# A change to a kernel

A Trainium2 kernel in raw Bass. Each change is traced through the code before it is run; then its result is given, and at the end why.

## The inputs

From the reference program:

~~~python
D_MODEL = 1024
BATCH = 1
SEQ = 256
DEPTH = 2
CTX_LEN = 256
GRID_W = 64
HEAD_DIM = 64
D_CONV = 256
CONV_W = 3
H_NA = 6
WIN_R_MAX = 8
WIN_C = 16
H_Q = 6
H_KV = 2
WINDOW = 128
BLK_Q = 128
ROPE_BASE = 10000.0
D_NA = H_NA * HEAD_DIM
D_SW = H_Q * HEAD_DIM
D_KV = H_KV * HEAD_DIM
D_MIX = D_CONV + D_NA + D_SW
N_BRANCH = 3
IN_COLS = 3 * D_CONV + 3 * D_NA + D_SW + 2 * D_KV + N_BRANCH * D_MODEL
N_GROUPS = 4
EXP_PER_GROUP = 8
N_EXPERTS = N_GROUPS * EXP_PER_GROUP
TOP_K = 2
D_EXPERT = 256
MOE_BLK = 256
EPS = 1e-6
NEG_INF = -1e30
kernel_name = "hybrid_conv_natten_swa_hmoe_dit"
_drawn_inputs = setup_inputs
def setup_inputs(seed: int = 0) -> dict:
    key = jax.random.key(seed)
    ks = jax.random.split(key, 26)
    f32 = jnp.float32
    def nrm(k, shape, scale):
        return jax.random.normal(k, shape, f32) * scale
    w_branch = jnp.concatenate([
        nrm(ks[12], (DEPTH, D_CONV, D_MODEL), D_CONV ** -0.5),
        nrm(ks[13], (DEPTH, D_NA, D_MODEL), D_NA ** -0.5),
        nrm(ks[14], (DEPTH, D_SW, D_MODEL), D_SW ** -0.5)], axis=1)
    return {
        "x": nrm(ks[0], (BATCH, SEQ, D_MODEL), 1.0),
        "c": nrm(ks[1], (BATCH, D_MODEL), 1.0),
        "ctx": nrm(ks[2], (BATCH, CTX_LEN, D_MODEL), 1.0),
        "c_ctx": nrm(ks[3], (D_MODEL,), 1.0),
        "w_mod": nrm(ks[4], (DEPTH, D_MODEL, 6 * D_MODEL), 0.5 * D_MODEL ** -0.5),
        "b_mod": nrm(ks[5], (DEPTH, 6 * D_MODEL), 0.02),
        "g_attn": 1.0 + nrm(ks[6], (DEPTH, D_MODEL), 0.05),
        "g_ffn": 1.0 + nrm(ks[7], (DEPTH, D_MODEL), 0.05),
        "w_in": nrm(ks[8], (DEPTH, D_MODEL, IN_COLS), D_MODEL ** -0.5),
        "conv_w": nrm(ks[9], (DEPTH, CONV_W, D_CONV), CONV_W ** -0.5),
        "rpb": nrm(ks[10], (DEPTH, H_NA, 2 * WIN_R_MAX - 1, 2 * WIN_C - 1), 0.1),
        "sinks": nrm(ks[11], (DEPTH, H_Q), 0.5),
        "w_branch": w_branch,
        "w_o": nrm(ks[15], (DEPTH, D_MODEL, D_MODEL), D_MODEL ** -0.5),
        "w_rg": nrm(ks[16], (DEPTH, D_MODEL, N_GROUPS), D_MODEL ** -0.5),
        "b_rg": nrm(ks[17], (DEPTH, N_GROUPS), 0.01),
        "w_re": nrm(ks[18], (DEPTH, D_MODEL, N_EXPERTS), D_MODEL ** -0.5),
        "b_re": nrm(ks[19], (DEPTH, N_EXPERTS), 0.01),
        "w_e_gate": nrm(ks[20], (DEPTH, N_EXPERTS, D_MODEL, D_EXPERT), D_MODEL ** -0.5),
        "w_e_up": nrm(ks[21], (DEPTH, N_EXPERTS, D_MODEL, D_EXPERT), D_MODEL ** -0.5),
        "w_e_down": nrm(ks[22], (DEPTH, N_EXPERTS, D_EXPERT, D_MODEL), D_EXPERT ** -0.5),
        "g_final": 1.0 + nrm(ks[23], (D_MODEL,), 0.05),
    }
def setup_inputs(seed=0):
    import zlib
    import numpy as np
    out = dict(_drawn_inputs(seed))
    spreads = {}
    factors = {'rpb': 23.741, 'sinks': 40.637, 'b_rg': 28.707, 'b_re': 7.946}
    for name, (base, spread) in spreads.items():
        noise = np.random.default_rng([zlib.crc32(name.encode()), seed]).standard_normal(out[name].shape)
        drawn = base * np.exp(spread * noise) if base else spread * noise
        out[name] = __import__('jax').numpy.asarray(drawn.astype(out[name].dtype))
    for name, factor in factors.items():
        out[name] = (out[name] * factor).astype(out[name].dtype)
    return out
~~~

## The kernel

This version passes the check below. Parts that the changes do not touch are left out, as marked.

~~~python
from contextlib import ExitStack
import numpy as np
import concourse.bass as bass
from concourse import mybir
P = 128
D = 1024
KD = D // P
SEQ, CTX, DEPTH = 256, 256, 2
NTOK = SEQ + CTX
GRID_W, HD, D_CONV, CONV_W = 64, 64, 256, 3
H_NA, WIN_R_MAX, WIN_C = 6, 8, 16
H_Q, H_KV, WINDOW = 6, 2, 128
# ... lines 13 to 29 left out
CW = 256
SLOTS = 6
NPAIR = NE // 2
# ... lines 33 to 37 left out
NQUAD = NPAIR // 2
# ... lines 39 to 54 left out
CONST_COLS = dict(ident=P, upper=P, ones=P, rot=P, flip=P, cos=SEQ, sin=SEQ, mask_na=GRID_W,
                  mask_win=2 * SEQ, iota=NE, iota_q=SEQ, slot0=NE, thr=NBK - 1, in_half=1, row_out=NPAIR)
def constants():
    p = np.arange(P)
    c = {"ident": np.eye(P), "ones": np.ones((P, P)),
# ... lines 60 to 98 left out
def weight_stream():
    out = []
    for l in range(DEPTH):
        if l == 0:
            out += [("mod", 0, 4 * sec + j) for _, sec in MODS[:2] for j in range(4)]
# ... lines 104 to 152 left out
BRANCH_OF = [b for b, ks in enumerate(BRANCH) for _ in ks]
# ... lines 154 to 171 left out
N_ACT_OUT = sum(by_act(o) for o in range(N_OUT))
N_DVE_OUT = N_OUT - N_ACT_OUT
def out_count(l, o):
    mine = by_act(o)
    n = sum(by_act(q) == mine for q in range(o + 1))
    return mine, n + l * (N_ACT_OUT if mine else N_DVE_OUT)
def last_out(l, c):
    return l * N_OUT + 1 + max(o for o, x in enumerate(OUTS[l]) if x[0] in ("chan", "val") and x[1] == c)
def steps(l):
    heads = [("na", h) for h in range(H_NA)] + [("win", g * 3 + h) for h in range(H_Q // H_KV) for g in range(H_KV)]
    return [(family, h, on_ctx) for on_ctx in ((False, True) if l < DEPTH - 1 else (False,)) for family, h in heads]
STEPS = [steps(l) for l in range(DEPTH)]
STEP0 = [0, len(STEPS[0])]
QT = [4, 2]
QN = [q * P for q in QT]
QT0 = [0, 4]
def lat_steps(l, s):
    return sum(not x[2] for k in range(l) for x in STEPS[k]) + sum(not x[2] for x in STEPS[l][:s + 1])
def width(l, s):
# ... lines 191 to 196 stand in the diff
    ctx = ExitStack()
    with ctx:
        def sb(name, shape, dt=F32):
            return ctx.enter_context(nc.sbuf_tensor(name, shape, dt))
        def rounded(name, shape):
            with nc.sbuf_tensor(name + "_r", shape, F32R) as view:
                pass
            return view, sb(name, shape)
        def sem(name):
            return ctx.enter_context(nc.semaphore(name))
        yd = nc.dram_tensor("expert_rows", (ROWS_D, D), F32, kind="Internal").ap()
        mod_rows = nc.dram_tensor("mod_rows", (DEPTH, 6, 2, D), F32, kind="Internal").ap()
        consts = sb("consts", [P, sum(CONST_COLS.values())])
        at, C = 0, {}
        for name, n in CONST_COLS.items():
            C[name] = consts[:, at:at + n]
            at += n
        ident = C["ident"]
        ring = sb("ring", [P, SLOTS, KD * CW])
        X = sb("X", [P, 4, D])
        h_hi, h_hi_f = rounded("h_hi", [P, KD, NTOK])
        h_lo, h_lo_f = rounded("h_lo", [P, KD, NTOK])
        w_hi_r, w_hi_f = rounded("w_hi", [P, AHEAD * KU * CW])
        w_lo_r, w_lo_f = rounded("w_lo", [P, AHEAD * KU * CW])
        w_hi, w_lo = (w[:, :].rearrange("p (a k n) -> p a k n", a=AHEAD, k=KU) for w in (w_hi_r, w_lo_r))
        arena_r, arena = rounded("arena", [P, 20, 512])
        modr = sb("modr", [P, DEPTH, 6, CW])
        gate_t = sb("gate_t", [P, 2, D])
# ... lines 225 to 230 left out
        g_rows = sb("g_rows", [P, DEPTH, CW])
# ... lines 232 to 276 left out
        spare = [[tile(8, 2), tile(10, 2)], [w_hi_f[:, :], w_lo_f[:, :]], [X[:, 2, :], X[:, 3, :]]]
        spare += [[h[:, 4 + 2 * k:6 + 2 * k, :].rearrange("p a b -> p (a b)") for k in range(2)] for h in (h_hi_f, h_lo_f)]
        mod_flat = modr[:, :, :, :].rearrange("p l a n -> p (l a n)")
        spare += [[mod_flat[:, k * D:(k + 1) * D] for k in range(2)], [gate_t[:, 1, :], tile(14, 2)],
                  [consts[:, 3 * P:3 * P + D], mod_flat[:, 2 * D:3 * D]]]
# ... lines 282 to 287 left out
        S = [att[:, 1032 * b:1032 * b + 1032].rearrange("p (t c) -> p t c", t=2) for b in range(3)]
# ... lines 289 to 306 left out
        upd = [att[:, 3072:3328], att[:, 3328:3584], att[:, 3584:3840], att[:, 3840:4096]]
        banks = ctx.enter_context(nc.psum_tensor("banks", [P, 8, 512], F32))
# ... lines 309 to 314 left out
        row_out = {key: sem(f"row_out{key[0]}_{key[1]}") for key in ((0, 2), (0, 5), (1, 2), (1, 5))}
# ... lines 316 to 330 left out
        spare_late_in = sem("spare_late_in")
# ... lines 332 to 368 left out
        p_turned = sem("p_turned")
        pt_dve = sem("pt_dve")
        pt_act = sem("pt_act")
        pv_done = sem("pv_done")
        o_ready = sem("o_ready")
        gate_done = sem("gate_done")
        branch_done = sem("branch_done")
        sig_ready = sem("sig_ready")
        gated = sem("gated")
        y_hi_ready = sem("y_hi_ready")
        y_lo_ready = sem("y_lo_ready")
        m_ready = sem("m_ready")
        m_pair = sem("m_pair")
        m_last = sem("m_last")
# ... lines 383 to 388 stand in the diff
        lgT_done = sem("lgT_done")
        lgT_out = sem("lgT_out")
        lgT_out_dve = sem("lgT_out_dve")
        lg_done = sem("lg_done")
        router_exp_in = sem("router_exp_in")
        router_exp = sem("router_exp")
        pick_ready = sem("pick_ready")
        rank_done = sem("rank_done")
        slots_ready = sem("slots_ready")
        meta_ready = sem("meta_ready")
        wts_ready = sem("wts_ready")
        yd_zero = sem("yd_zero")
        th_hi_ready = sem("th_hi_ready")
        th_lo_ready = sem("th_lo_ready")
# ... lines 403 to 423 left out
        got_in = [[sem(f"got_in{c}_{tt}") for tt in range(4)] for c in range(2)]
# ... lines 425 to 438 left out
        def chunk(key):
            return ring[:, AT[key] % SLOTS, :].rearrange("p (k n) -> p k n", n=CW)
        def mod_chunk(key):
            return ring[:, AT[key] % SLOTS, :].rearrange("p (k n) -> p k n", n=D)
# ... lines 443 to 450 left out
        COL_BANK = {(0, 1): (7, 0), (0, 0): (7, 0), (1, 1): (6, 0), (1, 0): (6, 2 * KD)}
# ... lines 452 to 460 left out
        Q0 = [0, NQUAD]
        ZEROED = 16 * ROWS_D // P
        def unit_read(u):
# ... lines 464 to 472 left out
            return wo_done, 4 * QT0[l] + QT[l] * (c + 1)
# ... lines 474 to 484 left out
        def out_place(l, what, c, arg):
            if what == "val":
                return vals[:, arg, (c - 6) * CW:(c - 5) * CW], CW
# ... lines 488 to 511 left out
        def _(sp):
# ... lines 513 to 520 left out
            def load(j, i=None, e=None):
# ... lines 522 to 526 left out
                if kind == "mod":
                    sec, j2 = divmod(c, 4)
                    src = t["w_mod"][l].rearrange("(p k) n -> p k n", k=KD)[:, 2 * j2:2 * j2 + 2, sec * D:(sec + 1) * D]
                    sp.dma_start(mod_chunk(STREAM[j]), src).then_inc(done, 16)
                elif kind in ("in", "gate"):
                    src = t["w_in"][l].rearrange("(p k) n -> p k n", k=KD)
                    if kind == "gate":
                        n, b = divmod(c, 3)
                        a = COL_G + b * D + n * CW
                        parts = [(0, a, CW)]
                    elif c <= 5:
                        parts = [(0, c * CW, CW)]
                    elif c == 6:
                        parts = [(0, COL_NV, CW)]
                    elif c == 7:
                        parts = [(0, COL_NV + CW, P), (P, COL_WV, P)]
# ... lines 543 to 550 left out
                elif kind == "branch":
                    w = t["w_branch"][l][:, c * CW:(c + 1) * CW]
# ... lines 553 to 558 left out
                elif kind == "wo":
                    src = t["w_o"][l].rearrange("(k p) n -> p k n", p=P)[:, :, c * CW:(c + 1) * CW]
# ... lines 561 to 565 left out
            def load_spare(l, b):
# ... lines 567 to 571 left out
                elif b == 2:
                    sp.wait_ge(upd_ready, 4 * QT[0])
                elif b == 5:
                    sp.wait_ge(col_ready, 4)
                elif b == 6:
                    sp.wait_ge(y_gated, QT0[1])
                    sp.wait_ge(th_lo_ready, QT0[1] + QT[1])
                else:
                    sp.wait_ge(wo_done, 4 * (QT0[l] + QT[l]))
# ... lines 581 to 602 left out
            for tt in range(4):
                rows = t["x" if tt < 2 else "ctx"][0]
                sp.dma_start(X[:, tt, :], rows[tt % 2 * P:(tt % 2 + 1) * P, :]).then_inc(x_in[tt], 16)
            j = 0
            for l in range(DEPTH):
# ... lines 608 to 614 left out
                while j < first:
# ... lines 616 to 633 left out
                    if j == AT[("in", 0, 2)]:
                        sp.dma_start(consts[:, P:], t["consts"][:, P:]).then_inc(consts_in, 16)
# ... lines 636 to 648 left out
        def _(pool):
# ... lines 650 to 674 left out
            def zero_rows():
                zero = att[:, 0:D]
# ... lines 677 to 693 left out
            def merge(l):
# ... lines 695 to 700 left out
                for pair in range(4):
                    for half in range(2):
                        pool.wait_ge(gated, 24 * l + 6 * pair + 2 + half + 1)
                        ins = pool.tensor_tensor(mT[:, 2 * pair + half, 0:n], sig[half][:, 0:n], sig[2 + half][:, 0:n], ALU.add)
                        if pair == 3:
                            ins.then_inc(m_pair, 1)
                            continue
                        ins.then_inc(pool_seq, 1)
                        seq[0] += 1
                    for half in range(2 if pair < 3 else 0):
                        pool.wait_ge(pool_seq, seq[0] - 1 + half)
                        pool.wait_ge(gated, 24 * l + 6 * pair + 4 + half + 1)
                        m = mT[:, 2 * pair + half, 0:n]
                        pool.tensor_tensor(m, m, sig[4 + half][:, 0:n], ALU.add).then_inc(m_ready, 1)
            def residual(l):
# ... lines 716 to 721 stand in the diff
            def store_rows(l):
                pool.wait_ge(yd_zero, ZEROED)
                pool.wait_ge(row_list_ready, l + 1)
                for p in range(NPAIR - 1):
                    n = E0[l] + p
                    pool.wait_ge(y_out, n + 1)
                    pool.indirect_dma_start(
                        out=yd, out_offset=bass.IndirectOffsetOnAxis(ap=rows_u[:, p:p + 1], axis=0),
                        in_=y_sb[n % 2], in_offset=None, bounds_check=ROWS_D - 1, oob_is_err=False)\
                        .then_inc(y_stored[n % 2], 16)
                    if l == 0 and p == SPARE[0][2] // 2:
                        rows_in(0, 5, gate_bc, gate_f_in[0])
            def combine(l):
# ... lines 735 to 750 left out
            for l in range(DEPTH):
                conv(l)
                rows_out(l, 2)
                if l:
                    pool.wait_ge(y_gated, QT0[1])
# ... lines 756 to 767 left out
        def _(pe):
            mm, turn = nc.tensor.matmul, nc.tensor.transpose
            def mod(l, sec, j2):
# ... lines 771 to 777 left out
                for k in (0, 1):
                    for q in range(4):
                        ins = mm(banks[32 * q:32 * q + 32, mod_bank(l, sec), 0:CW], cond32[:, 2 * j2 + k, :],
                                 w[:, k, q * CW:(q + 1) * CW], start=j2 == 0 and k == 0, stop=j2 == 3 and k == 1)
                ins.then_inc(mod_done, 1)
            def turn_h(l):
                pe.wait_ge(f_col_ready, 2 * (l + 1))
                for tt in range(QT[l]):
                    pe.wait_ge(f_x_dve, QT0[l] + tt + 1)
                    pe.wait_ge(f_x_act, QT0[l] + tt + 1)
                    s, b = divmod(tt, 2)
                    for k in range(KD):
                        if l == 0 and tt == 2 and k == 6:
                            pe.wait_ge(mod_out, MOD_AT[(0, 5)] + 1)
                        at = (k % 2) * SEQ + b * P
                        rows = htok[:, tt, k * P:(k + 1) * P] if l else htok[:, tt, k::KD]
# ... lines 794 to 799 stand in the diff
                    pe.wait_ge(mod_out, MOD_AT[(l, sec)] + 1)
                    for k in range(KD):
                        for j in range(4):
                            ins = mm(banks[32 * j:32 * j + 32, bank, 2 * k:2 * k + 2], modr[:, l, sec, k::KD],
                                     ident[:, 32 * j:32 * j + 2], start=True, stop=True)
                    ins.then_inc(f_cols_done, 1)
            def columns(l, sec):
                bank, at = COL_BANK[(l, sec)]
                pe.wait_ge(mod_out, MOD_AT[(l, sec)] + 1)
                for k in range(KD):
                    for j in range(4):
                        ins = mm(banks[32 * j:32 * j + 32, bank, at + 2 * k:at + 2 * k + 2], modr[:, l, sec, k::KD],
                                 ident[:, 32 * j:32 * j + 2], start=True, stop=True)
                ins.then_inc(cols_done, 1)
            def turn_xn(l, tt, ks):
                pe.wait_ge(xn_dve, 4 * l + tt + 1)
                pe.wait_ge(xn_act, 4 * l + tt + 1)
                s, b = divmod(tt, 2)
                if l and b == 0:
                    pe.wait_ge(y_gated, tt + 2)
                for k in ks:
                    at = (k % 2) * SEQ + b * P
                    ins = turn(banks[:, k // 2 * 2 + s, at:at + P], xn[tt][:, k::KD], ident)
                    if b and k % 2:
                        ins.then_inc(h_turned, 1)
            def split_units(key, outs, sides, done, rows=None, halfway=None):
                for q in range(UNITS):
# ... lines 827 to 830 left out
                    for out_ap, where in outs:
                        for kk in range(KU):
                            k = q * KU + kk
                            for p_, (a, b) in enumerate(sides(u % AHEAD, kk, k, where)):
                                ins = mm(out_ap, a, b, start=k == 0 and p_ == 0, stop=k == KD - 1 and p_ == 2)
# ... lines 836 to 850 left out
            def project(l):
                def bank(o):
# ... lines 853 to 858 left out
                for c in IN_ORDER:
                    mine = [(o, arg) for o, (what, ch, arg) in enumerate(OUTS[l]) if what in ("chan", "val") and ch == c]
                    if c in IN_TILES:
                        ns = {half: NTOK if tn >= T_NK else QN[l] for _, (half, tn) in mine}
                        split_units(("in", l, c), [(bank(o)[:, 0:ns[half]], half) for o, (half, _) in mine],
                                    chan_sides(ns), proj_done, (h_lo_ready, KD * l) if c == 0 else None)
                    else:
                        split_units(("in", l, c), [(bank(o)[:, 0:CW], tt) for o, tt in mine], val_sides, proj_done,
                                    halfway=(lambda: first_scores(l)) if c == IN_ORDER[-1] else None)
                    if c == 9:
                        pe.wait_ge(consts_in, 16)
                        pe.wait_ge(rev_in, 16 * 2 * H_NA * (l + 1))
                        for h in range(H_NA):
                            mm(bank(BIAS0 + h)[:, 0:6 * GRID_W], C["flip"], rev[:, h * 384:(h + 1) * 384],
                               start=True, stop=True).then_inc(proj_done, 1)
                    if c == 6:
                        for r in range(4):
# ... lines 876 to 880 left out
                            mm(bank(ROPE0 + r)[:, 0:SEQ], C["rot"], arena[:, tn, 0:SEQ], start=True, stop=True)\
# ... lines 882 to 894 left out
            def scores(l, s, part):
# ... lines 896 to 905 left out
                for b in range(2):
                    for e in range(2):
                        family, h, _ = STEPS[l][s + e]
                        tn, p0 = q_place(family, h)
                        kt = T_NK + h // 2 if family == "na" else T_WK
                        ins = mm(banks[:, 2 * e + part, b * SEQ:(b + 1) * SEQ],
# ... lines 912 to 915 left out
            def turn_p(l, s):
# ... lines 917 to 922 left out
                for b in range(2):
                    for q in range(2 if on_ctx else 4):
                        ins = turn(banks[:, 4 + b, q * P:(q + 1) * P], S[s % 3][:, b, q * P:(q + 1) * P], ident)
                ins.then_inc(p_turned, 1)
            def attend(l, s):
# ... lines 928 to 933 left out
                for q in range(n):
                    for e in range(2):
                        family, h, _ = STEPS[l][s + e]
                        v0 = h * HD if family == "na" else D_NA + (h // 3) * HD
                        ins = mm(banks[HD * e:HD * e + HD, O_BANK, 0:2 * P], vals[:, t0 + q, v0:v0 + HD], PT[e][:, q, :],
# ... lines 939 to 962 left out
            def merge(l):
                n = QN[l]
                def bank(pair, r):
                    q = 12 * pair + r
                    if q >= 8:
                        pr, rr = divmod(q - 8, 12)
# ... lines 969 to 973 left out
                for pair in range(4):
                    for b in range(3):
                        split_units(("gate", l, 3 * pair + b), [(bank(pair, 2 * b + half), half) for half in range(2)],
# ... lines 977 to 980 left out
                    for k in range(KD):
                        u = UNIT0[("branch", l, pair)] + k
                        b = BRANCH_OF[k]
                        if k == BRANCH[b][0]:
                            outs = [bank(pair, 6 + 2 * b + half) for half in range(2)]
# ... lines 986 to 988 left out
                        for half in range(2):
                            wh, wl = (w[:, u % AHEAD, 0, half * P:(half + 1) * P] for w in (w_hi, w_lo))
                            for p_, (wt, y) in enumerate(((wh, yh), (wh, yl), (wl, yh))):
                                ins = mm(outs[half], wt, y, start=k == BRANCH[b][0] and p_ == 0,
# ... lines 993 to 997 left out
            def out_proj(l):
                for c in range(4):
                    outs = []
                    for tt in range(QT[l]):
                        r = c * QT[l] + tt
                        if r >= 8:
                            pe.wait_ge(upd_ready, 4 * QT0[l] + r - 7)
                        outs.append((banks[:, r % 8, 0:CW], tt))
                    split_units(("wo", l, c), outs, val_sides, wo_done, (m_lo_ready, 8 * l) if c == 0 else None)
            def route(l):
                n = QN[l]
                done = 4 if l == 0 else 8
                for r, k in enumerate(HT_ORDER):
                    if r < 2:
                        pe.wait_ge(hT_act, done + 2)
                        pe.wait_ge(hT_dve, done + 2)
                    else:
                        pe.wait_ge(hT_dve if r % 2 else hT_act, done + r // 2 + 1)
# ... lines 1016 to 1021 stand in the diff
                    for half in range(2):
                        ins = mm(banks[:, 2, tt * NR:(tt + 1) * NR], lgT[half][:, tt * P:(tt + 1) * P], ident[0:NR, 0:NR],
                                 start=half == 0, stop=half == 1)
                ins.then_inc(lg_done, 1)
            def turn_rows(tiles):
                for tt in tiles:
                    if tt >= 2:
                        pe.wait_ge(th_hi_ready, tt - 1)
                    for k in range(KD):
                        ins = turn(banks[:, ROW_BANKS[tt][k // 4], k % 4 * P:(k % 4 + 1) * P], hT[k][:, tt * P:(tt + 1) * P], ident)
                    ins.then_inc(h_rows, 1)
            def ranks(l):
                pe.wait_ge(pick_ready, l + 1)
                nt = QT[l]
                pairs = both[:, 0:nt, :].rearrange("p t e -> p (t e)")
                mm(banks[:, 1, 0:nt * NE], C["upper"], pairs, start=True, stop=nt == 1)
                for u in range(1, nt):
                    ins = mm(banks[:, 1, u * NE:nt * NE], C["ones"], pairs[:, 0:(nt - u) * NE], start=False, stop=u == nt - 1)
                ins.then_inc(rank_done, 1)
                for u in range(nt):
                    ins = mm(banks[:, 2, 8 * NE:9 * NE], C["ones"], both[:, u, :], start=u == 0, stop=u == nt - 1)
# ... lines 1043 to 1045 left out
            def pick_x(l, picked, k, out):
                for tt in range(QT[l]):
                    for h in (th_hi, th_lo):
                        ins = mm(out, h[:, tt, k * P:(k + 1) * P], picked[:, tt, :],
                                 start=tt == 0 and h is th_hi, stop=tt == QT[l] - 1 and h is th_lo)
                return ins
            def widen(x, bank, ws):
                for k in range(KD):
                    for e, w in enumerate(ws):
                        ins = mm(banks[e * CAP:(e + 1) * CAP, bank, 0:DE], x[:, k, e * CAP:(e + 1) * CAP],
                                 w[:, k * DE:(k + 1) * DE], start=k == 0, stop=k == KD - 1)
                return ins
            def turn_hid(b, n):
                for k in range(2):
                    ins = turn(banks[:, H_BANK, k * P:k * P + n], hid[b][0:n, k::2], ident[0:n, 0:n])
                return ins
            def down(rows, ws, first_half=None):
                for half in range(2):
                    for k in range(2):
                        for e, w in enumerate(ws):
                            ins = mm(banks[e * CAP:(e + 1) * CAP, Y_BANK + half, :], rows[:, k, e * CAP:(e + 1) * CAP],
# ... lines 1067 to 1082 left out
            def step_x(l, d, q, i=None):
                n = Q0[l] + d
                if q == 0:
                    pe.wait_ge(sel_ready, lin(i, n - l, PPI // 2))
                if 4 * n + q >= 2:
                    pe.wait_ge(xeT_ready, lin(i, 4 * n + q - 1, 2 * PPI))
                for kk in range(2):
                    ins = pick_x(l, sel[n % 2], 2 * q + kk, banks[:, X_BANK + q % 2, kk * SEQ:(kk + 1) * SEQ])
                ins.then_inc(xe_turned, 1)
            def first_x(l):
# ... lines 1093 to 1097 left out
                for tt in range(nt):
                    pe.wait_ge(th_hi_ready, QT0[l] + tt + 1)
                    pe.wait_ge(sel_first, QT0[l] + tt + 1)
                    for k in (0, 1, 2, 3, 4, 5, 7, 6):
# ... lines 1102 to 1104 left out
                        mm(banks[:, k, 0:SEQ], th_hi[:, tt, k * P:(k + 1) * P], picked[:, tt, :], start=tt == 0, stop=False)
                for tt in range(nt):
                    pe.wait_ge(th_lo_ready, QT0[l] + tt + 1)
                    for k in range(KD):
                        ins = mm(banks[:, k, 0:SEQ], th_lo[:, tt, k * P:(k + 1) * P], picked[:, tt, :], start=False, stop=tt == nt - 1)
# ... lines 1110 to 1133 left out
            def step_d(l, p, i=None):
                n = E0[l] + p
                ws = []
                for e in (2 * p, 2 * p + 1):
# ... lines 1138 to 1144 left out
                    else:
                        landed(pe, ("ed", l, e), i)
                        w = slot_of(("ed", l, e))
                        ws.append([w[:, 0:D], w[:, D:2 * D]])
# ... lines 1149 to 1152 left out
            def turn_own(l):
                pe.wait_ge(own_ready, l + 1)
                for tt in range(QT[l]):
                    ins = turn(banks[:, X_BANK, tt * P:(tt + 1) * P], own[0][:, tt, :], ident)
                ins.then_inc(own_turned, 1)
            def own_sums(l):
                n = E0[l] + NPAIR - 1
                pe.wait_ge(own_t_ready, l + 1)
                for tt in range(QT[l]):
                    at = SUM_BANKS[tt]
                    if l == 0:
# ... lines 1164 to 1169 left out
                        for half in range(2):
                            mm(banks[:, at, :][:, half, :], ident, got[tt][0][:, half * 512:half * 512 + 512], start=True, stop=False)
                    for half in range(2):
# ... lines 1173 to 1176 left out
                        ins = mm(banks[:, at, :][:, half, :], own_t[:, tt * P:(tt + 1) * P], y_sb[n % 2][:, half * 512:half * 512 + 512],
                                 start=l > 0, stop=True)
                    ins.then_inc(own_sum_done, 1)
            def pair_step(l, p, i=None):
                d = p // 2 + 1
                ahead = p % 2 == 0 and d < NQUAD
                step_h(l, p, i)
                if p == CHECKED:
                    step_d(l, p)
                    turn_own(l)
                    if l == 0:
                        columns(1, 1)
                        columns(1, 0)
                    step_gu(l, p + 1)
                    return
                if ahead:
                    step_x(l, d, 0, i)
# ... lines 1194 to 1202 stand in the diff
                for p in range(2):
                    pair_step(l, p)
                with pe.Fori(0, LOOPED) as i:
                    for p in range(2, 2 + PPI):
                        pair_step(l, p, i)
                for p in range(TAIL, NPAIR):
                    if p == CHECKED:
                        spill(l)
                    pair_step(l, p)
                own_sums(l)
            def spill(l):
                pe.wait_ge(meta_ready, l + 1)
                n_spill = pe.value_load(meta[0:1, 0:1], min_val=0, max_val=SPILL[l])
                with pe.If(n_spill > 0):
                    pe.wait_ge(y_out, E0[l] + CHECKED)
                    pe.wait_ge(hid_ready, E0[l] + CHECKED + 1)
                    with pe.Fori(0, SPILL[l]) as b:
                        with pe.If(b < n_spill):
# ... lines 1221 to 1234 left out
                            down(spill_h, [[spill_d[:, 0:D], spill_d[:, D:2 * D]]]).then_inc(step, 1)
                    pe.wait_ge(step, n_spill * 12 + 2)
                    hold()
            for l in range(DEPTH):
# ... lines 1239 to 1246 left out
                    pe.wait_ge(col_ready, 1)
                    for j2 in range(4):
                        mod(0, 0, j2)
                    columns(0, 0)
                    pe.wait_ge(col_ready, 2)
                    for tt in (2, 3):
                        turn_xn(0, tt, (KD - 2, KD - 1))
                else:
                    pe.wait_ge(col_ready, 4)
                    for tt in range(4):
                        turn_xn(1, tt, range(KD))
                project(l)
                attention(l)
# ... lines 1260 to 1265 stand in the diff
                        mod(0, 5, j2)
                turn_h(l)
                route(l)
                if l == 0:
                    turn_rows((0, 1))
                for k, sec in MOD_ROUTE[l][1 - l:2 - l]:
# ... lines 1272 to 1278 stand in the diff
                        mod(k, sec, j2)
                experts(l)
        @block.scalar
        def _(act):
            seq = [0]
            fn = nc.scalar.activation
            def load_g():
                act.dma_start(g_bc, t["g_final"].partition_broadcast(P)).then_inc(g_in, 16)
            act.dma_start(cond[:, 0, :], t["c"][0].rearrange("(p k) -> p k", k=KD)).then_inc(cond_in, 16)
            act.dma_start(cond[:, 1, :], t["c_ctx"].rearrange("(p k) -> p k", k=KD)).then_inc(cond_in, 16)
            act.dma_start(consts[:, 0:P], t["consts"][:, 0:P]).then_inc(ident_in, 16)
            act.dma_start(g_col[:, :, :], t["g_attn"].rearrange("l (p k) -> p l k", k=KD)).then_inc(g_col_in, 16)
            act.wait_ge(cond_in, 32)
            fn(cond_s[:, :, :], cond[:, :, :], ACT.Silu).then_inc(cond_act, 1)
            def root_table():
# ... lines 1294 to 1300 stand in the diff
                m = 2 * l + 1
                act.wait_ge(ms_ready, MS0[m] + 1)
                fn(stat[:, 8:12], stat[:, 4:8], ACT.Sqrt).then_inc(std_ready, 1)
                act.wait_ge(f_rstd_ready, l + 1)
                for tt in range(QT[l]):
                    r = stat[:, 12 + tt:13 + tt]
                    if l:
                        ins = fn(htok[:, tt, :].rearrange("p (k s) -> p k s", k=KD)[:, :, 64:P],
                                 X[:, tt, 512:D].rearrange("p (s k) -> p k s", k=KD), ACT.Copy, scale=r)
                    else:
                        ins = fn(htok[:, tt, 640:D], X[:, tt, 640:D], ACT.Copy, scale=r)
                    ins.then_inc(f_x_act, 1)
                act.wait_ge(f_col_ready, 2 * (l + 1))
                for s in range(QT[l] // 2):
# ... lines 1315 to 1318 left out
            def square(l, tt):
# ... lines 1320 to 1323 left out
                fn(got[tt][0] if l else htok[:, tt, :], X[:, tt, :], ACT.Square, accum_out=stat[:, tt:tt + 1])\
                    .then_inc(sq_done, 1)
            def scale_x(l, tt):
# ... lines 1327 to 1329 left out
                fn(xn[tt][:, 512:D], X[:, tt, 512:D], ACT.Copy, scale=stat[:, 12 + tt:13 + tt]).then_inc(xn_act, 1)
# ... lines 1331 to 1408 left out
            def gates(l):
                n = QN[l]
                fn(stat[:, 17:18], ident[:, 0:1], ACT.Sigmoid)
# ... lines 1412 to 1452 left out
            def route(l):
                nt = QT[l]
                if l:
                    act.wait_ge(wo_done, 4 * (QT0[l] + nt))
                    for tt in range(nt):
                        act.wait_ge(f_x_act, QT0[l] + tt + 1)
                        act.wait_ge(f_x_dve, QT0[l] + tt + 1)
# ... lines 1460 to 1488 left out
            def take_last(l):
# ... lines 1490 to 1495 left out
                fn(y_sb[b][:, 512:D], banks[:, Y_BANK + 1, :], ACT.Copy).then_inc(y_out, 1)
# ... lines 1497 to 1588 left out
            for tt in range(2):
                act.wait_ge(x_moe, QT0[1] + tt + 1)
                fn(htok[:, tt, :], X[:, tt, :], ACT.Square, accum_out=stat[:, tt:tt + 1]).then_inc(sq_done, 1)
# ... lines 1592 to 1601 left out
        def _(dve):
# ... lines 1603 to 1612 left out
            def mod_add(l, sec):
# ... lines 1614 to 1618 left out
                ins = v.tensor_tensor(dst, banks[:, mod_bank(l, sec), 0:CW], dst, ALU.add)
# ... lines 1620 to 1624 left out
            def mean_square(l, tt):
                dve.wait_ge(sq_done, 4 * l + tt + 1)
                v.tensor_scalar(stat[:, 4 + tt:5 + tt], stat[:, tt:tt + 1], 1.0 / D, EPS, ALU.mult, ALU.add)\
                    .then_inc(ms_ready, 1)
            def scale_x(l, tt):
# ... lines 1630 to 1633 left out
                v.tensor_scalar(xn[tt][:, 0:512], X[:, tt, 0:512], r, None, ALU.mult).then_inc(xn_dve, 1)
            def columns(l, sec):
                bank, at = COL_BANK[(l, sec)]
                turned = banks[:, bank, at:at + 2 * KD].rearrange("p (k s) -> p k s", s=2)
# ... lines 1638 to 1669 left out
            def ffn_norm(l):
                m, nt = 2 * l + 1, QT[l]
                dve.wait_ge(f_sq_done, 4 * (QT0[l] + nt))
                link(v.tensor_reduce(stat[:, 0:nt], sq[:, 0:4 * nt].rearrange("p (t c) -> p t c", c=4), AX.X, ALU.add))
                v.tensor_scalar(stat[:, 4:8], stat[:, 0:4], 1.0 / D, EPS, ALU.mult, ALU.add).then_inc(ms_ready, 1)
                dve.wait_ge(std_ready, MS0[m] + 1)
                v.reciprocal(stat[:, 12:16], stat[:, 8:12]).then_inc(f_rstd_ready, 1)
                for n, (dst, bank) in enumerate(((f_mul, 0), (f_add, 1))):
                    dve.wait_ge(f_cols_done, 2 * l + n + 1)
                    v.tensor_copy(dst[:, :, :], banks[:, bank, 0:2 * KD].rearrange("p (k s) -> p k s", s=2))\
                        .then_inc(f_col_ready, 1)
                dve.wait_ge(f_rstd_ready, l + 1)
                for tt in range(nt):
                    r = stat[:, 12 + tt:13 + tt]
                    if l:
                        ins = v.tensor_scalar(htok[:, tt, :].rearrange("p (k s) -> p k s", k=KD)[:, :, 0:64],
                                              X[:, tt, 0:512].rearrange("p (s k) -> p k s", k=KD), r, None, ALU.mult)
                    else:
                        ins = v.tensor_scalar(htok[:, tt, 0:640], X[:, tt, 0:640], r, None, ALU.mult)
# ... lines 1689 to 1697 left out
            def rest_rows(l, tiles):
                for tt in tiles:
                    dve.wait_ge(th_hi_ready, QT0[l] + tt + 1)
# ... lines 1701 to 1748 left out
            def attention(l, first, last):
# ... lines 1750 to 1752 left out
                for s in range(first, last):
# ... lines 1754 to 1795 left out
                    if s < n:
# ... lines 1797 to 1799 left out
                        v.tensor_reduce(negmax[:, s % 3, :], buf[:, :, 0:w], AX.X, ALU.max, negate=True)\
# ... lines 1801 to 1854 left out
                split_w(("wo", l, 0), 3)
                for half in range(2):
                    product(4 + half)
                    m = mT[:, 6 + half, 0:n]
                    dve.wait_ge(m_pair, 2 * l + half + 1)
                    dve.wait_ge(gated, 24 * l + 18 + 4 + half + 1)
                    v.tensor_tensor(m, m, sig[4 + half][:, 0:n], ALU.add).then_inc(m_last, 1)
                merged_lo(6)
                merged_lo(7)
            def residual(l):
                dve.wait_ge(gate_a_in, 16 * (2 + l))
                for c in range(4):
                    split_ahead(split_w, ("wo", l, c), ("wo", l, c + 1) if c < 3 else None)
                    for tt in range(QT[l]):
# ... lines 1869 to 1877 stand in the diff
                v.tensor_copy(lgT[1][:, 0:QN[l]], banks[64:64 + NR, 0, 0:QN[l]]).then_inc(lgT_out_dve, 1)
                link(v.memset(g8[:, :, :], NEG))
                dve.wait_ge(lg_done, l + 1)
                link(v.tensor_tensor(lg[:, 0:nt, :], banks[:, 2, 0:nt * NR].rearrange("p (t n) -> p t n", t=nt),
                                     b_router[:, :].unsqueeze(1).to_broadcast([P, nt, NR]), ALU.add))
                link(v.tensor_copy(g8[:, 0:nt, 0:NG], lg[:, 0:nt, 0:NG]))
                for tt in range(nt):
                    ins = v.max(top_g[:, tt, :], g8[:, tt, :])
                link(ins)
                for tt in range(nt):
                    ins = v.max_index(idx_g[:, tt, :], top_g[:, tt, :], g8[:, tt, :])
                link(ins)
                v.tensor_tensor(g8[:, 0:nt, :], g8[:, 0:nt, :], top_g[:, 0:nt, 0:1].to_broadcast([P, nt, 8]),
                                ALU.subtract).then_inc(router_exp_in, 1)
# ... lines 1892 to 1917 left out
            def weights(l):
                nt = QT[l]
                dve.wait_ge(router_exp, 2 * l + 2)
                link(v.tensor_reduce(rt[:, 4:4 + nt], g8[:, 0:nt, :], AX.X, ALU.add))
# ... lines 1922 to 1929 left out
            def own_rows(l):
                nt = QT[l]
                dve.wait_ge(wts_ready, l + 1)
                link(v.tensor_scalar(last_slot[:, :, 0:nt], slots_f[:, :, 0:nt], -float(LAST0), None, ALU.add))
                for c in range(2):
                    for tt in range(nt):
                        ins = v.tensor_scalar(own[c][:, tt, :], C["iota_q"][:, 0:P], last_slot[:, c, tt:tt + 1],
                                              wts[:, c, tt:tt + 1], ALU.is_equal, ALU.mult)
                link(ins)
                v.tensor_tensor(own[0][:, 0:nt, :], own[0][:, 0:nt, :], own[1][:, 0:nt, :], ALU.add).then_inc(own_ready, 1)
# ... lines 1940 to 1948 left out
            def select(l, d, i=None):
                n = Q0[l] + d
                slots = sel_slot[:, :, 0:QT[l]]
                if d == 0:
                    v.tensor_copy(slots, slots_f[:, :, 0:QT[l]]).then_inc(sel_slot_ready, 1)
                    dve.wait_ge(sel_slot_ready, n + 1)
                    for tt in range(QT[l]):
                        link(v.tensor_scalar(sel_one[:, tt, :], C["iota_q"][:, 0:SEQ], sel_slot[:, 1, tt:tt + 1], None, ALU.is_equal))
                        v.scalar_tensor_tensor(sel[n % 2][:, tt, :], C["iota_q"][:, 0:SEQ], sel_slot[:, 0, tt:tt + 1],
                                               sel_one[:, tt, :], ALU.is_equal, ALU.add).then_inc(sel_first, 1)
                    return
                else:
                    ins = v.tensor_scalar(slots, slots, -float(SEQ), None, ALU.add)
                ins.then_inc(sel_slot_ready, 1)
                dve.wait_ge(sel_slot_ready, lin(i, n + 1, PPI // 2))
                equal(l, sel_one, SEQ).then_inc(sel_one_ready, 1)
                if n >= 2:
                    dve.wait_ge(xe_turned, lin(i, 4 * (n - 1), 2 * PPI))
                dve.wait_ge(sel_one_ready, lin(i, n - l, PPI // 2))
                either(l, sel[n % 2], sel_one, SEQ).then_inc(sel_ready, 1)
            def place(l, later):
                nt = QT[l]
                ge = rt[:, 56:56 + 2 * nt].rearrange("p (c t) -> p c t", c=2)
                def picked(dst, table):
                    link(v.tensor_tensor(prod[:, 0, 0:nt, :], pick[:, 0, 0:nt, :], table, ALU.mult))
                    link(v.tensor_tensor(prod[:, 1, 0:nt, :], pick[:, 1, 0:nt, :], table, ALU.mult))
                    link(v.tensor_reduce(dst, prod[:, :, 0:nt, :], AX.X, ALU.add))
# ... lines 1976 to 1978 left out
                if not later:
# ... lines 1980 to 1989 left out
                    select(l, 0)
# ... lines 1991 to 1996 left out
                link(v.tensor_reduce(nx, over, AX.X, ALU.add))
# ... lines 1998 to 2018 left out
            def spill_plan(l):
# ... lines 2020 to 2023 left out
                for half in range(2):
# ... lines 2025 to 2029 left out
                    link(v.tensor_reduce(own[:, 1 + half * hb:1 + (half + 1) * hb], cc, AX.X, ALU.add))
# ... lines 2031 to 2033 left out
            def take_xT(l, d, q, i=None):
                n = Q0[l] + d
                if q == 0 and n >= 2:
                    dve.wait_ge(e_up_done, lin(i, 2 * n - 2, PPI))
                dve.wait_ge(xe_turned, lin(i, 4 * n + q + 1, 2 * PPI))
                if d == 0:
                    at = [banks[:, 2 * q + kk, 0:SEQ] for kk in range(2)]
                else:
                    at = [banks[:, X_BANK + q % 2, kk * SEQ:(kk + 1) * SEQ] for kk in range(2)]
                if l == 0 and d == 0:
                    ins = v.tensor_copy(xeT[n % 2][:, 2 * q, :], at[0])
                elif l == 0:
                    ins = v.tensor_copy(xeT[n % 2][:, 2 * q:2 * q + 2, :],
                                        banks[:, X_BANK + q % 2, :].rearrange("p (k s) -> p k s", k=2))
                else:
                    for kk in range(1 if d == 0 else 2):
                        k = 2 * q + kk
                        ins = v.tensor_scalar(xeT[n % 2][:, k, :], at[kk],
                                              f_mul[:, k, 0:1], f_add[:, k, 0:1], ALU.mult, ALU.add)
                ins.then_inc(xeT_ready, 1)
# ... lines 2054 to 2067 left out
            def take_y(p, i=None):
                n = E0[1] + p
                b = n % 2
                dve.wait_ge(y_stored[b], lin(i, stores(n, b), 16 * PPI // 2))
                if p == NPAIR - 1:
                    dve.wait_ge(y_half, 2)
                    v.tensor_tensor(y_sb[b][:, 0:512], banks[:, Y_BANK, :], gate_bc[0][:, 0:512], ALU.mult).then_inc(y_half_out, 1)
                    dve.wait_ge(down_done, n + 1)
                    v.tensor_tensor(y_sb[b][:, 512:D], banks[:, Y_BANK + 1, :], gate_bc[0][:, 512:D], ALU.mult).then_inc(y_out, 1)
                    return
                dve.wait_ge(down_done, lin(i, n + 1, PPI))
                v.tensor_tensor(y_sb[b], banks[:, Y_BANK:Y_BANK + 2, :].rearrange("p a b -> p (a b)"), gate_bc[0], ALU.mult)\
                    .then_inc(y_out, 1)
            def pair_step(l, p, i=None):
                d = p // 2 + 1
# ... lines 2083 to 2089 stand in the diff
                        columns(1, 1)
                        columns(1, 0)
                    take_hid(l, p + 1)
                    return
                if ahead:
                    take_xT(l, d, 0, i)
# ... lines 2096 to 2107 stand in the diff
                select(l, 1)
                take_hid(l, 0)
                if l:
                    dve.wait_ge(gate_f_in[1], 16)
                pair_step(l, 0)
                place(l, True)
                row_list(l)
                pair_step(l, 1)
                weights(l)
                spill_plan(l)
                with dve.Fori(0, LOOPED) as i:
                    for p in range(2, 2 + PPI):
                        pair_step(l, p, i)
# ... lines 2121 to 2126 stand in the diff
                step = spill_step[l]
                slots = sel_slot[:, :, 0:QT[l]]
                link(v.tensor_scalar(slots, slots_f[:, :, 0:QT[l]], -float(MAIN), None, ALU.add))
                with dve.If(n_spill > 0):
                    with dve.Fori(0, SPILL[l]) as b:
                        with dve.If(b < n_spill):
                            dve.wait_ge(step, b * 12 + 1)
                            equal(l, sel_spill_one, CAP).then_inc(step, 1)
                            dve.wait_ge(step, b * 12 + 2)
                            either(l, sel_spill, sel_spill_one, CAP).then_inc(step, 1)
                            dve.wait_ge(step, b * 12 + 4)
                            v.tensor_scalar(slots, slots, -float(CAP), None, ALU.add).then_inc(step, 1)
                            if l == 0:
                                ins = v.tensor_copy(xeT[0][:, :, 0:CAP], banks[:, X_BANK:X_BANK + 2, :]
# ... lines 2141 to 2159 left out
            def gathered_row(tt, c):
                x = X[:, tt, :]
                dve.wait_ge(got_in[c][tt], 32)
                link(v.scalar_tensor_tensor(x, got[tt][c], wts_got[:, c, tt:tt + 1], x, ALU.mult, ALU.add))
            def final_scale(tt):
                dve.wait_ge(std_ready, MS0[4] + tt + 1)
                link(v.reciprocal(stat[:, 12 + tt:13 + tt], stat[:, 8 + tt:9 + tt]))
                for at in ((slice(0, D),), (slice(0, 512), slice(512, D)))[tt]:
                    v.scalar_tensor_tensor(htok[:, tt, at], X[:, tt, at], stat[:, 12 + tt:13 + tt], g_bc[:, at],
# ... lines 2169 to 2185 left out
            def add_own(l, tt):
                x = X[:, tt, :]
                halves = [(slice(512 * half, 512 * half + 512), banks[:, SUM_BANKS[tt], :][:, half, :]) for half in range(2)]
                dve.wait_ge(own_sum_done, QT0[l] + tt + 1)
# ... lines 2190 to 2204 left out
            for l in range(DEPTH):
# ... lines 2206 to 2227 left out
                if l:
                    continue
# ... lines 2230 to 2248 left out
def kernel(**inputs):
# ... lines 2250 to 2255 left out
    given["consts"] = constants()
# ... lines 2257 to 2259 left out
    out = nc.dram_tensor("out", (1, SEQ, D), F32, kind="ExternalOutput").ap()
    program(nc, t, out)
    return run_bass_kernel_spmd(nc, [arrays], core_ids=[0]).results[0]["out"]
~~~

## The check

Each version is built for the chip and then run in the instruction-level simulator with its race detector on. The run must end, and the outputs must be finite and agree with the reference within bounds. A version can fail by a data race, a semaphore race, a deadlock, NaN or inf, wrong values, a read of memory that it has not written, or a refusal by the build. The simulator fills memory that was never written with NaN and refuses most reads of bytes that still belong to an earlier tile.

## Change 1, to the kernel above

~~~diff
--- before.py
+++ after.py
@@ -191,6 +191,11 @@
     family, _, on_ctx = STEPS[l][s]
     return (CTX if on_ctx else NTOK) + (family == "win")
 SMALL = 16 * 6
+def by_dve(l, c, tt):
+    return c == 3 and tt % 2 == 1
+def x_adds(l, c, tt):
+    before = sum(not by_dve(k, q, t) for k in range(l) for q in range(4) for t in range(QT[k]))
+    return before + sum(not by_dve(l, q, t) for q in range(4) for t in range(QT[l]) if (q, t) <= (c, tt))
 def lin(i, first, per):
     return first if i is None else i * per + first
 def program(nc, t, out):
@@ -383,6 +388,7 @@
         wo_done = sem("wo_done")
         upd_ready = sem("upd_ready")
         x_attn = sem("x_attn")
+        x_attn_dve = sem("x_attn_dve")
         x_moe = sem("x_moe")
         m_hi_ready = sem("m_hi_ready")
         m_lo_ready = sem("m_lo_ready")
@@ -716,6 +722,8 @@
                 for c in range(4):
                     for tt in range(QT[l]):
                         r = c * QT[l] + tt
+                        if by_dve(l, c, tt):
+                            continue
                         pool.wait_ge(upd_ready, 4 * QT0[l] + r + 1)
                         x = X[:, tt, c * CW:(c + 1) * CW]
                         pool.tensor_tensor(x, x, upd[r % 4], ALU.add).then_inc(x_attn, 1)
@@ -794,6 +802,9 @@
                         ins = turn(banks[:, k // 2 * 2 + s, at:at + P], rows, ident)
                         if b and k % 2:
                             ins.then_inc(h_turned, 1)
+            def keep_clock(n, bank):
+                for _ in range(n):
+                    mm(banks[:, bank, 0:3 * P], ident, consts[:, 0:3 * P], start=True, stop=True)
             def ffn_columns(l):
                 pe.wait_ge(upd_ready, 4 * (QT0[l] + QT[l]) - 6)
                 for sec, bank in ((4, 0), (3, 1)):
@@ -1016,6 +1027,8 @@
                     p0 = r % 2 * 64
                     ins = mm(banks[p0:p0 + NR, 0, 0:n], w_router[:, k, :], hT[k][:, 0:n], start=r < 2, stop=r >= KD - 2)
                 ins.then_inc(lgT_done, 1)
+                if l:
+                    keep_clock(1, 3)
                 pe.wait_ge(lgT_out, l + 1)
                 pe.wait_ge(lgT_out_dve, l + 1)
                 for tt in range(QT[l]):
@@ -1194,9 +1207,11 @@
                 if p + 1 < NPAIR:
                     step_gu(l, p + 1, i)
                 if ahead:
-                    for q in (1, 2, 3):
-                        step_x(l, d, q, i)
+                    step_x(l, d, 1, i)
+                    step_x(l, d, 2, i)
                 step_d(l, p, i)
+                if ahead:
+                    step_x(l, d, 3, i)
             def experts(l):
                 first_x(l)
                 step_gu(l, 0)
@@ -1260,6 +1275,9 @@
                 merge(l)
                 out_proj(l)
                 ffn_columns(l)
+                if l:
+                    pe.wait_ge(upd_ready, 4 * (QT0[l] + QT[l]) - 4)
+                    keep_clock(2, 3)
                 pe.wait_ge(upd_ready, 4 * (QT0[l] + QT[l]))
                 if l == 0:
                     for j2 in range(4):
@@ -1272,7 +1290,9 @@
                     for j2 in range(4):
                         mod(k, sec, j2)
                 ranks(l)
-                if l == 0:
+                if l:
+                    keep_clock(2, 3)
+                else:
                     turn_rows((2, 3))
                 for k, sec in MOD_ROUTE[l][2 - l:]:
                     for j2 in range(4):
@@ -1294,7 +1314,10 @@
                 fn(stat[:, 16:17], ident[:, 0:1], ACT.Sqrt)
             def ffn_squares(l, c):
                 for tt in range(QT[l]):
-                    act.wait_ge(x_attn, 4 * QT0[l] + c * QT[l] + tt + 1)
+                    if by_dve(l, c, tt):
+                        act.wait_ge(x_attn_dve, QT0[l] // 2 + tt // 2 + 1)
+                    else:
+                        act.wait_ge(x_attn, x_adds(l, c, tt))
                     at = slice(c * CW, (c + 1) * CW)
                     fn(htok[:, tt, at], X[:, tt, at], ACT.Square, accum_out=sq[:, 4 * tt + c:4 * tt + c + 1]).then_inc(f_sq_done, 1)
             def ffn_norm(l):
@@ -1869,9 +1892,14 @@
                         r = c * QT[l] + tt
                         dve.wait_ge(wo_done, 4 * QT0[l] + r + 1)
                         if r >= 4:
-                            dve.wait_ge(x_attn, 4 * QT0[l] + r - 3)
+                            dve.wait_ge(x_attn, x_adds(l, *divmod(r - 4, QT[l])))
                         v.tensor_tensor(upd[r % 4], banks[:, r % 8, 0:CW], gate_bc[tt // 2][:, c * CW:(c + 1) * CW],
                                         ALU.mult).then_inc(upd_ready, 1)
+                dve.wait_ge(upd_ready, 4 * (QT0[l] + QT[l]))
+                for tt in range(QT[l]):
+                    if by_dve(l, 3, tt):
+                        x = X[:, tt, 3 * CW:D]
+                        v.tensor_tensor(x, x, upd[(3 * QT[l] + tt) % 4], ALU.add).then_inc(x_attn_dve, 1)
             def route(l):
                 nt = QT[l]
                 dve.wait_ge(lgT_done, l + 1)
@@ -2083,7 +2111,6 @@
                 ahead = p % 2 == 0 and d < NQUAD
                 take_hidT(l, p, i)
                 if p == CHECKED:
-                    own_rows(l)
                     if l:
                         take_y(p)
                     else:
@@ -2096,12 +2123,14 @@
                 if p + 1 < NPAIR:
                     take_hid(l, p + 1, i)
                 if ahead:
-                    for q in (1, 2, 3):
+                    for q in (1, 2):
                         take_xT(l, d, q, i)
                 if l:
                     take_y(p, i)
-                if ahead and d + 1 < NQUAD:
-                    select(l, d + 1, i)
+                if ahead:
+                    take_xT(l, d, 3, i)
+                    if d + 1 < NQUAD:
+                        select(l, d + 1, i)
             def experts(l):
                 for q in range(4):
                     take_xT(l, 0, q)
@@ -2121,6 +2150,7 @@
                 for p in range(TAIL, NPAIR):
                     if p == CHECKED:
                         spill(l)
+                        own_rows(l)
                     pair_step(l, p)
             def spill(l):
                 n_spill = dve.value_load(meta[0:1, 0:1], min_val=0, max_val=SPILL[l])
~~~

### Trace

**Step 1. Hunks in order.**
- `by_dve`, `x_adds`: c = 3 with odd tt goes to DVE; a counter over the remaining Pool adds.
- New semaphore `x_attn_dve`.
- Pool `residual` skips the `by_dve` pairs.
- `keep_clock`: dummy fp32 matmuls `ident` × `consts[:, 0:384]` into a given bank.
- `route` (PE), layer 1: one dummy into bank 3 after `lgT_done`.
- `pair_step` (PE): `step_x` q = 3 moves behind `step_d`.
- Main PE loop, layer 1: wait `upd_ready`, two dummies into bank 3 after `ffn_columns`; two more after `ranks`.
- ACT `ffn_squares`: split waits.
- DVE `residual`: the `x_attn` wait is recounted, and a tail loop adds `upd` into X.
- DVE `pair_step`: `own_rows` leaves it; `take_xT` q = 3 moves behind `take_y`, with `select` after it.
- DVE `experts`: `own_rows(l)` after `spill(l)`.

**Step 2. Counts of `x_attn`.** With QT = [4, 2], layer 0 has 16 adds, less (3,1) and (3,3): Pool makes 14. Layer 1 has 8, less (3,1): 7, total 21. ACT, layer 0: x_adds(0,0,0) = 1; x_adds(0,2,3) = 12; x_adds(0,3,0) = 13; x_adds(0,3,2) = 14. Layer 1: x_adds(1,0,0) = 15; x_adds(1,3,0) = 14 + 6 + 1 = 21. Every target is reached, and each equals the count after the very add being squared. `x_attn_dve`: layer 0 waits for 1 (tt 1) and 2 (tt 3); layer 1 waits for 4//2 + 0 + 1 = 3. DVE issues those increments in that order. The counts agree.

**Step 3. Recycling of `upd`.** DVE at r ≥ 4 waits on x_adds of r − 4. Layer 0, r = 4: x_adds(0,0,0) = 1, the reader of `upd[0]`. r = 9: divmod(5,4) = (1,1), count 6. r = 15: (2,3), count 12. Layer 1, r = 7: divmod(3,2) = (1,1), count 14 + 4 = 18. r − 4 never lands on c = 3, so the freed slot's reader is always Pool. The DVE-read slots are 13 % 4 = 1 and 15 % 4 = 3 in layer 0, and 7 % 4 = 3 in layer 1; nothing in that loop rewrites them afterwards. Layer 1's r = 1 and 3 write them on DVE itself, with DVE waits such as `f_sq_done` in between, and that count needs squares made after `x_attn_dve`.

**Step 4. Is the DVE add ordered on both operands?** The Trainium skill says a same-engine read-after-write on the Vector engine needs a semaphore. `dve.wait_ge(upd_ready, 4 * (QT0[l] + QT[l]))` gives 16, then 24, all of DVE's own products: met. X columns 768 to 1023: Pool's adds touch other (c, tt) blocks. The earlier reader is ACT's `scale_x`, `X[:, tt, 512:D]`, which signals `xn_act`; PE's `turn_xn` waits on that, and DVE waits on `wo_done`, which PE reaches far later. In layer 1 the same chain covers earlier writers that ACT's squares had to see. Operands are SBUF on the same 128 partitions, fp32: legal.

**Step 5. Readers after the add.** ACT squares wait on `x_attn_dve`. DVE `ffn_norm` waits `f_sq_done` for all squares, then reads X; ACT's copies wait `f_rstd_ready`, which follows. Could ACT and DVE block each other? The DVE adds stand before `ffn_norm`, and depend only on DVE's own products. No cycle. Unprinted waits on `x_attn` cannot be checked; the two printed ones were converted.

**Step 6. `keep_clock` operands.** N = 384 fp32 is 1536 bytes, inside a 2 KiB bank. `consts[:, 0:384]` is ident, upper, ones. Is it overwritten by weights? spare[7] is `consts[:, 3*P:3*P+D]`, starting at 384: disjoint. The load of `consts[:, P:]` was awaited by `consts_in` in `project`. All is written before use.

**Step 7. Bank 3 after `ffn_columns(1)`.** `out_proj(1)` puts r in bank r % 8, r from 0 to 7; bank 3 is r = 3 alone. DVE signals r = 3 at `upd_ready` 16 + 4 = 20; the new wait is 4·6 − 4 = 20. So the read is complete before PE writes, and no collision remains. DVE continues with banks 4 to 7. The wait cannot hang, since `wo_done` is already issued. `turn_h(1)` uses banks k//2·2 + s with s = 0: 0, 2, 4, 6.

**Step 8. Bank 3 in `route(1)` and after `ranks(1)`.** Lgt uses bank 0, `lg` bank 2, `ranks` banks 1 and 2, ACT/DVE take hT from 0, 2, 4, 6. Bank 3 has no printed reader until `first_x`, which writes with `start=tt == 0` on the same in-order PE queue, so the junk in columns 0 to 255, which `first_x` writes, is replaced. What of `mod(k, sec, j2)` from `MOD_ROUTE[1]`? `mod_bank` and `MOD_ROUTE` are left out; whether layer 1 holds any mod there is not shown, so this stays open without evidence against it.

**Step 9. PE/DVE order around q = 3.** Take layer 1, p = 0, d = 1, n = Q0 + 1. PE: x0, gu(1), x1, x2, d(0), x3. DVE: xT0, hid(1), xT1, xT2, y(0), xT3, select(2). x2 waits xeT_ready 4n + 1 (xT0); x3 waits 4n + 2 (xT1), which precedes `take_y`. `take_y` needs `down_done` from d(0), issued before x3. xT3 needs xe_turned 4n + 4. No ring: each wait points to something earlier in both lists. Had only one side moved, `take_y` or xT3 would matter; both moved.

**Step 10. Loop counts and last trip.** Per pair of p, four xe_turned and four xeT_ready remain, so the `lin(i, ·, 2 * PPI)` values stay right. X banks alternate on q % 2: x3 reuses the bank of q = 1. Next quad's x0 waits 4(n+1) − 1 = 4n + 3, which is xT2, the same bank. `select` for n + 1 waits xe_turned 4n, all readers of `sel[(n+1) % 2]`. `step_gu` for the new quad comes in the odd pair, after xT3 in DVE's list; its own wait is left out. With d = NQUAD − 1, xT3 still runs because it sits under `if ahead`, while `select` keeps its inner test.

**Step 11. `own_rows` moved.** Formerly after `take_hidT` at CHECKED, itself after `spill`; now just before it. Its inputs: `wts_ready`, `slots_f`, `iota_q`, all settled before. `iota_q` lies past column 1728, outside spare[7], which ends at 1408. PE's `turn_own` waits `own_ready`, met earlier now. Is the previous reader of `own` finished? Layer 0's PE reading precedes `own_sum_done`, awaited by DVE in `add_own`. Aliasing of `own` with another buffer is not printed. `take_hidT` needs nothing that `own_rows` now delays in a cycle. It runs outside the `Fori`, once per layer.

**Step 12. Weighing.** No printed line yields a fault. The riskiest new access is PE's write to bank 3 beside DVE's reading of it, closed by `pe.wait_ge(upd_ready, 4 * (QT0[l] + QT[l]) - 4)`. What remains are unseen lines: a mod bank in layer 1, an alias of `own`, another wait on `x_attn`. The forecast is that the version passes.

Verdict before the run: it passes the check (chance of passing: 85 in 100).

### Result

The version passed the check. It also gave the right result on a Trainium2 chip.

## Why change 1 passed

A near version failed with a data race:

~~~text
RaceCondition: Single-core race (core 0)
WRITE(consts) without proper synchronization with prior op READ(consts) which is PE instruction #5797, but this WRITE is only synchronized with PE instructions through #5791. The current op is SDMA packets on HWDGE queue of SP (qSPDynamicHW) engines 0,1,2,3,4,5,6,7,8,9,10,11,12,13,14,15 (#259 on engine 0).
Prior Instruction I-8543 :  PE Matmult out=[dt.float32@banks_set+1536:[[4096, 128], [1, 512]]] in=[dt.float32@consts_set:[[2072, 128], [1, 512]], dt.float32@consts_set:[[2072, 128], [1, 128]]] start_tensor_calc=True stop_tensor_calc=True tile_size=(128, 128) tile_position=(0, 0) 
[cut]
~~~

From that version to this one:

~~~diff
--- before.py
+++ after.py
@@ -805,5 +805,5 @@
             def keep_clock(n, bank):
                 for _ in range(n):
-                    mm(banks[:, bank, :], ident, consts[:, 0:512], start=True, stop=True)
+                    mm(banks[:, bank, 0:3 * P], ident, consts[:, 0:3 * P], start=True, stop=True)
             def ffn_columns(l):
                 pe.wait_ge(upd_ready, 4 * (QT0[l] + QT[l]) - 6)
~~~

The place nearest to breaking is `keep_clock`, which this change adds. Its matmuls read `consts` late in layer 1, where part of that tensor is also listed as a spare slot that a later DMA overwrites: `spare` holds `consts[:, 3*P:3*P+D]`, columns 384 to 1407.

The line that keeps it right is `mm(banks[:, bank, 0:3 * P], ident, consts[:, 0:3 * P], start=True, stop=True)`. It reads columns 0 to 383 (`ident`, `upper`, `ones`) and so meets no byte of the spare slot.

The near version read `consts[:, 0:512]`. Its columns 384 to 511 lie in the spare slot. The message names that pair: a PE Matmult whose moving operand is 512 columns of `consts` and whose output is at 1536, which is bank 3, against a WRITE(consts) by SDMA packets on SP's queue, ordered with PE only through #5791 while the read is #5797. Which `keep_clock` call it was is not printed, and the wait that let the DMA go is partly in left-out lines.

The deciding rule comes from the message and the code: a DMA may overwrite bytes only when it is synchronized, directly or through other engines' waits, with every engine's reads of them. Narrowing the read removes the overlap, so no wait is needed. The passing kernel before the change had no `keep_clock`.

The trace in hindsight. Step 6 decided it: it set the read of columns 0 to 383 against `consts[:, 3*P:3*P+D]`, "starting at 384: disjoint", the boundary that the near version crossed. Recounted, the semaphore targets of steps 2, 3, 7, 9 and 10 hold. Steps 5, 8, 10 and 11 rested partly on left-out lines: other `x_attn` waits, `mod_bank` and `MOD_ROUTE`, the wait in `step_gu`, and aliases of `own`. The pass settles those doubts for the check, and the right result on the chip agrees. Step 12 ranked the bank 3 write as riskiest; the near run broke on the `consts` read instead, which step 6 had already closed.

To carry over. When a change adds a dummy or late read of a constants tensor, compare its exact column range with every view of that tensor that is reused as a DMA destination, here `consts[:, 3*P:3*P+D]`.
